# A change to a kernel

A Trainium2 kernel in raw Bass. Each change is traced through the code before it is run; then its result is given, and at the end why.

## The inputs

From the reference program:

~~~python
D_MODEL = 1024
BATCH = 1
SEQ = 256
DEPTH = 2
GRID_W = 64
CTX_LEN = 256
N_MIXERS = 3
EXPAND = 2
D_INNER = EXPAND * D_MODEL
NORM_EPS = 1e-6
RWKV_HEAD = 64
RWKV_HEADS = D_INNER // RWKV_HEAD
RWKV_DECAY_LORA = 64
RWKV_ICLR_LORA = 64
RWKV_VRES_LORA = 32
RWKV_N_MU = 6
RWKV_GN_EPS = 64e-5
HYENA_EMB = 33
HYENA_FILTER_WIDTH = 64
HYENA_SIN_W = 1.0
HYENA_FAST_DECAY = 0.3
HYENA_SLOW_DECAY = 1.5
HYENA_TARGET = 1e-2
HGRN_KEY = 128
HGRN_HEADS = D_INNER // HGRN_KEY
HGRN_VAL = D_INNER // HGRN_HEADS
HGRN_CHUNK = 32
D_MIX = D_MODEL
CHUNK = 128
A_GROUPS = 4
A_WIDTH = D_MIX // 4
A_HEAD = A_WIDTH // A_GROUPS
B_GROUPS = 4
B_WIDTH = D_MIX // 4
CONV_W = 3
C_HEADS = 4
C_WIDTH = D_MIX // 2
C_HEAD = C_WIDTH // C_HEADS
ROPE_BASE = 10000.0
D_PROJ = 2 * A_WIDTH + 3 * B_WIDTH + 4 * C_WIDTH
D_FF = 2816
MACARON = 0.5
EPS = 1e-6
_drawn_inputs = setup_inputs
def setup_inputs(seed=0):
    out = dict(first_inputs(seed))
    for name, value in second_inputs(seed + 1).items():
        if name != "x":
            out[name + "_2"] = value
    return out
def setup_inputs(seed=0):
    import zlib
    import numpy as np
    out = dict(_drawn_inputs(seed))
    spreads = {}
    factors = {'l0_a0': 3.077, 'l0_ln_b': 6.067}
    for name, (base, spread) in spreads.items():
        noise = np.random.default_rng([zlib.crc32(name.encode()), seed]).standard_normal(out[name].shape)
        drawn = base * np.exp(spread * noise) if base else spread * noise
        out[name] = jnp.asarray(drawn.astype(out[name].dtype))
    for name, factor in factors.items():
        out[name] = (out[name] * factor).astype(out[name].dtype)
    return out
~~~

## The kernel

This version passes the check below. Parts that the changes do not touch are left out, as marked.

~~~python
from contextlib import ExitStack
import numpy as np
import concourse.bass as bass
from concourse import mybir
ALU = mybir.AluOpType
# ... lines 6 to 11 stand in the diff
S = 256
NT = S // P
E = 2 * D
ET = E // P
HEAD = 64
LORA = 64
FF = 2816
FT = FF // P
WIDE = 512
EPS = 1e-6
GN_EPS = 64e-5
CH = 64
AW = 256
CW = 512
CHEADS = 4
PROJ = 2 * AW + 3 * AW + 4 * CW
EMB, HW = 33, 64
SLOTS = 4
SMALL = 16 * 14
class Phase:
    def __init__(self, nc, pool):
        self.nc, self.pool, self.used = nc, pool, {}
        self.stack = ExitStack()
    def __enter__(self):
        self.block = self.stack.enter_context(self.nc.Block())
        return self
    def __getitem__(self, name):
        if name not in self.used:
            self.used[name] = self.pool[len(self.used)]
        return self.used[name]
    def __exit__(self, *exc):
        self.stack.__exit__(*exc)
        if exc[0] is None:
            if self.used:
                self.nc.sync.sem_clear(range(self.pool[0].num, self.pool[len(self.used) - 1].num + 1))
            self.nc.all_engine_barrier()
        return False
class Ring:
    def __init__(self, ph, buf):
        self.ph, self.buf, self.pieces = ph, buf, []
        self.counts = [0] * SLOTS
    def load(self, sp, parts, free):
        i = len(self.pieces)
        slot = i % SLOTS
        if i >= SLOTS:
            sp.wait_ge(*free)
        for dst, src in parts(self.buf[:, slot, :]):
            sp.dma_start(dst, src).then_inc(self.ph[f"panel_landed_{slot}"], 16)
            self.counts[slot] += 16
        self.pieces.append(self.counts[slot])
    def wait(self, pe, i):
        pe.wait_ge(self.ph[f"panel_landed_{i % SLOTS}"], self.pieces[i])
        return self.buf[:, i % SLOTS, :]
def chan(v):
    return v.rearrange("(k p) -> p k", p=P)
class Program:
    def __init__(self, nc, ctx, a, out):
        self.nc, self.a, self.out, self.n = nc, a, out, 0
        def sb(name, *shape):
            return ctx.enter_context(nc.sbuf_tensor(name, [P, *shape], F32))
        self.sems = [ctx.enter_context(nc.semaphore(f"s{i}")) for i in range(90)]
        self.psum = ctx.enter_context(nc.psum_tensor("psum", [P, 8, WIDE], F32))
        self.ring = sb("ring", SLOTS, KT * WIDE)
        self.x = sb("x", NT, D)
        self.xn = sb("xn", NT, D)
        self.hT = sb("hT", KT, 2 * S)
# ... lines 78 to 82 left out
        self.gain = sb("gain", KT)
        self.cond = sb("cond", KT, 2)
        self.shift, self.scale = sb("shift", 2, KT), sb("scale", 2, KT)
        self.post = sb("post", D)
# ... lines 87 to 89 left out
    def scratch(self, ctx):
        def sb(*shape):
            self.n += 1
            return ctx.enter_context(self.nc.sbuf_tensor(f"scratch{self.n}", [P, *shape], F32))
        return sb
    def load_start(self):
        nc = self.nc
        with self.phase() as ph:
# ... lines 98 to 108 left out
            def _(act):
# ... lines 110 to 113 left out
                act.activation(self.cond[:, :, :], self.cond[:, :, :], ACT.Silu).then_inc(ph["cond_ready"], 1)
    def norm_dve_stats(self, ph, dve, x, n=NT):
        for t in range(n):
            dve.tensor_tensor_reduce(out=self.xn[:, t, :], in0=x[:, t, :], in1=x[:, t, :], scale=1.0, scalar=0.0,
                                     op0=ALU.mult, op1=ALU.add, accum_out=self.ss[:, t:t + 1]).then_inc(ph["squares"], 1)
        dve.wait_ge(ph["squares"], n)
        dve.tensor_scalar(self.ms[:, 0:n], self.ss[:, 0:n], 1.0 / D, EPS, ALU.mult, ALU.add).then_inc(ph["mean_square"], 1)
    def norm_pool(self, ph, pool, n=NT):
        pool.wait_ge(ph["mean_square"], 1)
        pool.tensor_tensor(self.rstd[:, 0:n], self.ms[:, 0:n], self.half[:, 0:n], ALU.pow).then_inc(ph["rstd_ready"], 1)
    def norm_dve_scale(self, ph, dve, x, n=NT):
# ... lines 125 to 127 left out
    def norm_pe(self, ph, pe, bank=4):
        pe.wait_ge(ph["xn_ready"], NT)
        for k in range(KT):
# ... lines 131 to 133 left out
            mm.then_inc(ph["turned"], 1)
    def norm_act(self, ph, act, scale, bias=None, bank=4, at=0):
        for k in range(KT):
            if k // 2 % 2 == 0:
                act.wait_ge(ph["turned"], (k // 2 + 1) * 2)
                act.activation(self.hT[:, k, at:at + S], self.psum[:, bank + k // 2, k % 2 * S:(k % 2 + 1) * S], ACT.Identity,
                               scale=scale[:, k:k + 1], bias=bias[:, k:k + 1] if bias is not None else 0.0).then_inc(ph["h_even"], 1)
    def norm_dve_turn(self, ph, dve, scale, bias=None, bank=4, at=0):
        for k in range(KT):
            if k // 2 % 2 == 1:
                dve.wait_ge(ph["turned"], (k // 2 + 1) * 2)
                src = self.psum[:, bank + k // 2, k % 2 * S:(k % 2 + 1) * S]
                if bias is None:
                    ins = dve.tensor_scalar(self.hT[:, k, at:at + S], src, scale[:, k:k + 1], None, ALU.mult)
                else:
                    ins = dve.tensor_scalar(self.hT[:, k, at:at + S], src, scale[:, k:k + 1], bias[:, k:k + 1], ALU.mult, ALU.add)
                ins.then_inc(ph["h_odd"], 1)
    def norm_wait(self, ph, eng):
        eng.wait_ge(ph["h_even"], KT // 2)
        eng.wait_ge(ph["h_odd"], KT // 2)
    def mixer(self, l):
        a, psum, hT, ident = self.a, self.psum, self.hT, self.ident
        kp = "a (k p) n -> p (a k) n"
        order = [1280, 1792, 2304, 2816, 0, 512, 1024]
        width = [WIDE] * 6 + [AW]
        with ExitStack() as ctx:
            sb = self.scratch(ctx)
# ... lines 161 to 170 left out
            v, sg = sb(NT, CW), sb(NT, CW)
# ... lines 172 to 179 left out
            with self.phase() as ph:
                ring = Ring(ph, self.ring)
                @ph.block.sync
                def _(sp):
                    for i, (c, w) in enumerate(zip(order, width)):
                        def parts(slot):
                            yield (slot.rearrange("p (k n) -> p k n", n=WIDE)[:, :, 0:w],
                                   a["w_in_2"][bass.ds(l, 1)].rearrange(kp, p=P)[:, :, c:c + w])
                        ring.load(sp, parts, (ph["proj_ready"], [2, 4, 6, 8][i - SLOTS] if i >= SLOTS else 0))
                    for i in range(2):
                        def parts(slot):
                            yield (slot.rearrange("p (k n) -> p k n", n=D),
                                   a["w_out_2"][bass.ds(l, 1)].rearrange(kp, p=P)[:, 4 * i:4 * i + 4, :])
                        ring.load(sp, parts, (ph["proj_ready"], [8, 12][i]))
                @ph.block.scalar
                def _(act):
                    with self.nc.allow_non_contiguous_dma(reason="small vectors"):
                        act.dma_start(self.gain[:, :], a["mix_norm_2"][bass.ds(l, 1)].rearrange("a (k p) -> p (a k)", p=P)).then_inc(ph["gain_in"], 16)
# ... lines 198 to 212 left out
                    self.norm_act(ph, act, self.gain)
                    for t in range(NT):
                        act.wait_ge(ph["proj_ready"], 5 + t)
                        act.activation(v[:, t, :], psum[:, t, :], ACT.Copy).then_inc(ph["v_ready"], 1)
                    for t in range(NT):
                        act.wait_ge(ph["proj_ready"], 7 + t)
                        act.activation(sg[:, t, :], psum[:, 2 + t, :], ACT.Silu).then_inc(ph["gate_ready"], 1)
# ... lines 220 to 223 left out
                    for i in range(3):
                        act.wait_ge(ph["proj_ready"], 11 + i)
                        act.activation(bcx[:, 2 * i:2 * i + 2, :], psum[:, [2, 3, 0][i], :].rearrange("p (c s) -> p c s", c=2), ACT.Copy).then_inc(ph["bcx_ready"], 1)
                @ph.block.gpsimd
                def _(pool):
# ... lines 229 to 231 left out
                    for n, (var_in, out_sem, cnt) in enumerate(((ph["var_a"], ph["rs_a"], 8), (ph["var_c"], ph["rs_c"], 8))):
# ... lines 233 to 235 left out
                def _(dve):
# ... lines 237 to 239 left out
                    self.norm_dve_turn(ph, dve, self.gain)
# ... lines 241 to 272 left out
                    for j in range(8):
                        dve.tensor_scalar(vg[:, j, :], vg[:, j, :], mv[:, j, 0:1], rs[:, j:j + 1], ALU.subtract, ALU.mult).then_inc(ph["va_scaled"], 1)
# ... lines 275 to 306 left out
                    for j in range(8):
                        dve.tensor_scalar(ret[:, j // 4, (j % 4) * P:(j % 4 + 1) * P], rg[j], mv[:, 8 + j, 0:1], rs[:, 8 + j:9 + j],
                                          ALU.subtract, ALU.mult).then_inc(ph["ret_scaled"], 1)
                    dve.wait_ge(ph["gate_ready"], 2)
                    for t in range(NT):
# ... lines 312 to 314 left out
                        dve.tensor_tensor(ret[:, t, :], ret[:, t, :], sg[:, t, :], ALU.mult).then_inc(ph["ret_gated"], 1)
# ... lines 316 to 318 left out
                    for t in range(NT):
                        for n in range(2):
                            dve.wait_ge(ph["out_ready"], 2 * t + n + 1)
                            xs = self.x[:, t, n * WIDE:(n + 1) * WIDE]
                            dve.tensor_tensor(xs, psum[:, 2 * t + n, :], xs, ALU.add).then_inc(ph["x_ready"], 1)
                @ph.block.tensor
                def _(pe):
                    self.norm_pe(ph, pe)
                    self.norm_wait(ph, pe)
                    def panel(i):
                        return ring.wait(pe, i).rearrange("p (k n) -> p k n", n=WIDE)
                    def by_token(i, bank, c0=0, n=WIDE, at=0, one=False):
                        w = panel(i)
                        for t in range(NT):
                            dst = psum[:, bank, at + t * n:at + (t + 1) * n] if one else psum[:, bank + t, :]
                            for k in range(KT):
                                mm = pe.matmul(dst, hT[:, k, t * P:(t + 1) * P], w[:, k, c0:c0 + n], start=(k == 0), stop=(k == KT - 1))
                            if not one or t == NT - 1:
                                mm.then_inc(ph["proj_ready"], 1)
                    def by_channel(i, bank, c0):
                        w = panel(i)
                        for c in range(2):
                            for k in range(KT):
                                mm = pe.matmul(psum[:, bank, c * S:(c + 1) * S], w[:, k, c0 + c * P:c0 + (c + 1) * P], hT[:, k, 0:S],
# ... lines 343 to 389 left out
                    for t in range(NT):
                        for h in range(CHEADS):
                            hs = slice(h * P, (h + 1) * P)
                            mm = pe.matmul(psum[:, 2 + t, hs], pT[:, t, h, :], v[:, t, hs], start=True, stop=(t == 0))
                            if t:
                                mm = pe.matmul(psum[:, 2 + t, hs], qx[:, h, :], kv[:, hs], start=False, stop=True)
                        mm.then_inc(ph["ret_ready"], 1)
                    for t in range(NT):
                        pe.wait_ge(ph["ret_gated"], t + 1)
                        for h in range(CHEADS):
                            mm = pe.transpose(psum[:, 4 + t, h * P:(h + 1) * P], ret[:, t, h * P:(h + 1) * P], ident[:, :])
                        mm.then_inc(ph["yc_turned"], 1)
                    pe.wait_ge(ph["bcx_ready"], 3)
                    pe.wait_ge(ph["va_ready"], 1)
                    pe.wait_ge(ph["ya_ready"], 1)
                    pe.wait_ge(ph["yb_ready"], 1)
                    pe.wait_ge(ph["yc_ready"], 2)
                    w = [ring.wait(pe, 7 + i).rearrange("p (k n) -> p k n", n=D) for i in range(2)]
                    for t in range(NT):
                        for n in range(2):
                            for k in range(KT):
                                mm = pe.matmul(psum[:, 2 * t + n, :], yT[:, k, t * P:(t + 1) * P], w[k // 4][:, k % 4, n * WIDE:(n + 1) * WIDE],
                                               start=(k == 0), stop=(k == KT - 1))
                            mm.then_inc(ph["out_ready"], 1)
    def group_stats(self, ph, dve, groups, bn, mv, var, at, done):
        n = len(groups)
        for j, g in enumerate(groups):
            dve.bn_stats(bn[:, at + j, :], g).then_inc(ph[f"stats_{at}"], 1)
        for j in range(n):
            dve.wait_ge(ph[f"stats_{at}"], j + 1)
            dve.bn_aggr(mv[:, at + j, :], bn[:, at + j, :]).then_inc(ph[f"aggregated_{at}"], 1)
        dve.wait_ge(ph[f"aggregated_{at}"], n)
        dve.tensor_scalar(var[:, at:at + n], mv[:, at:at + n, 1], EPS, None, ALU.add).then_inc(done, 1)
    def finish(self, normed=True):
        x, a = self.x, self.a
        with ExitStack() as ctx:
            gain = ctx.enter_context(self.nc.sbuf_tensor([P, D], F32))
            with self.phase() as ph:
                @ph.block.sync
                def _(sp):
                    if normed:
                        sp.dma_start(gain[:, :], a["final_norm_2"].partition_broadcast(P)).then_inc(ph["gain_in"], 16)
                    for t in range(NT):
                        if normed:
                            sp.wait_ge(ph["y_ready"], t + 1)
                        sp.dma_start(self.out[0, t * P:(t + 1) * P, :], (self.xn if normed else x)[:, t, :]).then_inc(ph["stored"], 16)
                    sp.wait_ge(ph["stored"], 16 * NT)
                if not normed:
                    return
                @ph.block.gpsimd
                def _(pool):
                    self.norm_pool(ph, pool)
                @ph.block.vector
                def _(dve):
                    self.norm_dve_stats(ph, dve, x)
                    dve.wait_ge(ph["rstd_ready"], 1)
                    dve.wait_ge(ph["gain_in"], 16)
                    for t in range(NT):
# ... lines 448 to 463 stand in the diff
                        def parts(slot):
# ... lines 465 to 501 stand in the diff
                            dve.scalar_tensor_tensor(out=self.x[:, t, n * WIDE:(n + 1) * WIDE], in0=psum[:, 4 + 2 * t + n, :],
                                                     scalar=0.5, in1=self.x[:, t, n * WIDE:(n + 1) * WIDE],
                                                     op0=ALU.mult, op1=ALU.add).then_inc(ph["x_ready"], 1)
# ... lines 505 to 536 stand in the diff
            sb = self.scratch(ctx)
            tiles = [sb(P) for _ in range((total + P - 1) // P)]
            with self.phase() as ph:
                @ph.block.sync
                def _(sp):
                    at = n = 0
                    for r in rows:
                        done = 0
                        while done < r.shape[0]:
                            k = min(r.shape[0] - done, P - at % P)
                            sp.dma_start(tiles[at // P][at % P:at % P + k, :], r[done:done + k, :]).then_inc(ph["rows_in"], 16)
                            done, at, n = done + k, at + k, n + 1
                    self.row_loads = n
                @ph.block.tensor
                def _(pe):
                    pe.wait_ge(ph["rows_in"], 16 * self.row_loads)
                    for i, tile in enumerate(tiles):
                        n = min(P, total - i * P)
                        pe.transpose(self.psum[:, i, 0:n], tile[0:n, :], self.ident[0:n, 0:n]).then_inc(ph["rows_turned"], 1)
                @ph.block.vector
                def _(dve):
                    for i in range(len(tiles)):
                        n = min(P, total - i * P)
                        dve.wait_ge(ph["rows_turned"], i + 1)
                        dve.tensor_copy(cols[:, i * P:i * P + n], self.psum[:, i, 0:n]).then_inc(ph["cols_ready"], 1)
    def adaln(self, l, conds):
        a, psum = self.a, self.psum
        with ExitStack() as ctx:
            sb = self.scratch(ctx)
            bias, ada = sb(3 * D), sb(3 * D)
            panels = 3 * D // WIDE
            with self.phase() as ph:
                ring = Ring(ph, self.ring)
                @ph.block.sync
                def _(sp):
                    for j in range(panels):
                        def parts(slot):
                            yield (slot.rearrange("p (k n) -> p k n", n=WIDE),
                                   a["ada_w"][l].rearrange("(k p) n -> p k n", p=P)[:, :, j * WIDE:(j + 1) * WIDE])
                        ring.load(sp, parts, (ph["ada_ready"], j - SLOTS + 1))
                @ph.block.scalar
                def _(act):
                    act.dma_start(bias[0:2, :], a["ada_b"][l].partition_broadcast(2)).then_inc(ph["bias_in"], 16)
                    act.dma_start(self.post[:, :], a["norm_post"][l].partition_broadcast(P)).then_inc(ph["post_in"], 16)
                    with self.nc.allow_non_contiguous_dma(reason="a gain vector"):
                        act.dma_start(self.gain[:, :], chan(a["norm_pre"][l])).then_inc(ph["gain_in"], 16)
                @ph.block.tensor
                def _(pe):
                    for j in range(panels):
                        w = ring.wait(pe, j).rearrange("p (k n) -> p k n", n=WIDE)
                        for k in range(KT):
                            mm = pe.matmul(psum[0:2, j, :], self.cond[:, k, :], w[:, k, :], start=(k == 0), stop=(k == KT - 1))
                        mm.then_inc(ph["ada_ready"], 1)
                    pe.wait_ge(ph["biased"], panels)
                    for k in range(2 * KT):
                        mm = pe.transpose(psum[:, 6, 2 * k:2 * k + 2], ada[0:2, k * P:(k + 1) * P], self.ident[0:2, 0:2])
                    mm.then_inc(ph["ada_turned"], 1)
                    for n in range(2):
                        mm = pe.matmul(psum[:, n, :], self.ones[0:1, :], ada[0:1, 2 * D + n * WIDE:2 * D + (n + 1) * WIDE], start=True, stop=True)
                    mm.then_inc(ph["gate_spread"], 1)
                @ph.block.vector
                def _(dve):
                    dve.wait_ge(ph["bias_in"], 16)
                    for j in range(panels):
                        dve.wait_ge(ph["ada_ready"], j + 1)
                        dve.tensor_tensor(ada[0:2, j * WIDE:(j + 1) * WIDE], psum[0:2, j, :], bias[0:2, j * WIDE:(j + 1) * WIDE], ALU.add).then_inc(ph["biased"], 1)
# ... lines 603 to 605 left out
                    for c in range(conds):
                        dve.tensor_copy(self.shift[:, c, :], cols[:, c, 0:KT]).then_inc(ph["shift_ready"], 1)
                        dve.scalar_tensor_tensor(out=self.scale[:, c, :], in0=cols[:, c, KT:2 * KT], scalar=1.0, in1=self.gain[:, :],
# ... lines 609 to 611 left out
                    for n in range(2):
                        s = slice(n * WIDE, (n + 1) * WIDE)
                        dve.tensor_tensor(self.post[:, s], self.post[:, s], psum[:, n, :], ALU.mult).then_inc(ph["post_ready"], 1)
    def norm_first(self, x, c, at):
        with self.phase() as ph:
            @ph.block.vector
            def _(dve):
                self.norm_dve_stats(ph, dve, x)
                self.norm_dve_scale(ph, dve, x)
                self.norm_dve_turn(ph, dve, self.scale[:, c, :], self.shift[:, c, :], at=at)
# ... lines 622 to 628 left out
            def _(act):
                self.norm_act(ph, act, self.scale[:, c, :], self.shift[:, c, :], at=at)
    def out_first(self, l, uT):
        a, psum = self.a, self.psum
        with self.phase() as ph:
            ring = Ring(ph, self.ring)
            @ph.block.sync
            def _(sp):
                for q in range(ET // 4):
                    def parts(slot):
                        yield (slot.rearrange("p (k n) -> p k n", n=D),
                               a["w_out"][l].rearrange("(k p) n -> p k n", p=P)[:, 4 * q:4 * q + 4, :])
                    ring.load(sp, parts, None)
            @ph.block.tensor
            def _(pe):
                for q in range(ET // 4):
                    w = ring.wait(pe, q).rearrange("p (k n) -> p k n", n=D)
                    for i in range(4):
                        e = 4 * q + i
                        for t in range(NT):
                            for n in range(2):
                                mm = pe.matmul(psum[:, 2 * t + n, :], uT[:, e, t * P:(t + 1) * P], w[:, i, n * WIDE:(n + 1) * WIDE],
# ... lines 651 to 657 left out
            def _(dve):
                o = self.hT[:, :, :].rearrange("p k s -> p (k s)")[:, 0:NT * D].rearrange("p (t d) -> p t d", t=NT)
                for t in range(NT):
                    for n in range(2):
                        dve.wait_ge(ph["out_ready"], 2 * t + n + 1)
                        dve.tensor_copy(o[:, t, n * WIDE:(n + 1) * WIDE], psum[:, 2 * t + n, :]).then_inc(ph["out_copied"], 1)
# ... lines 664 to 672 left out
    def rwkv_mixes(self, mix, lora, cols):
        a, psum, hT = self.a, self.psum, self.hT
        groups = [(0, "r", S), (1, "k", 2 * S), (2, "v", 2 * S), (3, "g", S), (4, "w", 2 * S), (5, "a", 2 * S)]
        with ExitStack() as ctx:
            sb = self.scratch(ctx)
# ... lines 678 to 680 left out
            wl = self.ring[:, 0, 0:KT * 256].rearrange("p (k n) -> p k n", n=256)
            with self.phase() as ph:
# ... lines 683 to 686 left out
                def _(dve):
                    n = 0
                    def diff(dst, other, own):
                        nonlocal n
                        dve.tensor_tensor(dst, other, own, ALU.subtract).then_inc(ph["shifted"], 1)
# ... lines 692 to 696 left out
                    for q in range(4):
                        for k in (2 * q, 2 * q + 1):
                            h, d = hT[:, k, 0:S], xx[:, k, 0:S]
# ... lines 700 to 712 left out
                    for k in range(KT):
                        h, d = hT[:, k, S:2 * S], xx[:, k, S:2 * S]
# ... lines 715 to 721 left out
                    for g, name, w in groups[4:] + groups[:4]:
# ... lines 723 to 725 left out
                        for k in range(KT):
                            dve.scalar_tensor_tensor(out=dst[:, k, 0:w], in0=xx[:, k, 0:w], scalar=cols[:, g * KT + k:g * KT + k + 1],
                                                     in1=hT[:, k, 0:w], op0=ALU.mult, op1=ALU.add).then_inc(ph["mixed"], 1)
# ... lines 729 to 742 left out
    def rwkv_room(self, sb):
        C, XC, BD = self.C, self.XC, self.BD
        room = [self.ring[:, 2:SLOTS, :].rearrange("p s n -> p (s n)"), self.x[:, :, :].rearrange("p t d -> p (t d)")]
        left = [2 * KT * WIDE, NT * D]
        at = [0, 0]
        def carve(*shape):
            n = int(np.prod(shape))
            q = 0 if at[0] + n <= left[0] else 1
            if at[q] + n > left[q]:
                return sb(*shape)[(slice(None),) * (1 + len(shape))]
            v = room[q][:, at[q]:at[q] + n]
            at[q] += n
            names = "abc"[:len(shape)]
            if len(shape) > 1:
                v = v.rearrange(f"p ({' '.join(names)}) -> p {' '.join(names)}", **{c: n for c, n in zip(names, shape)})
# ... lines 758 to 761 left out
        r.w = self.ring[:, 1, :].rearrange("p (k j n) -> p k j n", j=4, n=P)
        bk = self.ring[:, 0, :].rearrange("p (q c n) -> p q c n", q=4, n=BD)
        r.btok, r.ktok = [bk[:, z] for z in range(2)], [bk[:, 2 + z] for z in range(2)]
        r.U = [self.hT[:, 2 * z:2 * z + 2, :].rearrange("p k (c n) -> p (k c) n", n=BD) for z in range(2)]
        r.T = [self.hT[:, 4 + 2 * z:6 + 2 * z, :].rearrange("p k (c n) -> p (k c) n", n=BD) for z in range(2)]
# ... lines 767 to 781 left out
        r.cur, r.ln, r.D = sb(10), sb(2), sb(2, C)
# ... lines 783 to 787 left out
    def rwkv_step(self, r, head, tail, mix, lora, prm, uT):
        a, psum, ident = self.a, self.psum, self.ident
# ... lines 790 to 793 left out
        heads = (slice(0, CH), slice(CH, P))
# ... lines 795 to 806 left out
        with self.phase() as ph:
# ... lines 808 to 825 left out
            def _(pe):
                def project():
# ... lines 828 to 836 left out
                    def rank(what, z, b):
                        zs = slice(LORA * z, LORA * z + LORA)
# ... lines 839 to 956 left out
                if doing_tail:
                    for z in range(2):
# ... lines 959 to 964 left out
                        for q, src in enumerate((r.bbd[z], r.kbd[z])):
# ... lines 966 to 990 left out
            def _(act):
                def take():
                    act.wait_ge(ph["proj_ready"], 1)
                    act.activation(r.K, psum[:, 4, :], ACT.Copy).then_inc(ph["k_ready"], 1)
# ... lines 995 to 1002 left out
                    act.activation(r.Rr, psum[:, 5, 0:S], ACT.Copy).then_inc(ph["r_ready"], 1)
                    act.activation(r.G, psum[:, 5, S:2 * S], ACT.Copy).then_inc(ph["graw_ready"], 1)
# ... lines 1005 to 1017 left out
                if doing_head:
                    for j in range(4):
                        act.wait_ge(ph["b_turned"], j + 1)
                        act.activation(four(r.B[j // 2], j % 2), bank(j), ACT.Copy).then_inc(ph["b_ready"], 1)
                    for m in range(LEVELS):
                        for j in range(4):
# ... lines 1024 to 1027 left out
                            act.activation(four(r.T[z], half), bank((4 if m == 0 else 0) + j), ACT.Copy).then_inc(ph["t_level"], 1)
                    for n in range(C):
                        for z in range(2):
# ... lines 1031 to 1034 left out
                            act.activation(r.Rs[z], psum[:, z, 0:BD], ACT.Copy).then_inc(ph[f"rhs_{z}"], 1)
                        for z in range(2):
                            c = order[z][n]
                            if 0 < n < C - 1:
                                act.activation(r.DS[z], r.St[z], ACT.Copy, scale=r.D[:, z, c:c + 1]).then_inc(ph[f"ds_{z}"], 1)
# ... lines 1040 to 1043 left out
                if doing_tail:
                    act.wait_ge(ph["proj_ready"], 4)
                    act.wait_ge(ph["zeroed"], 1)
                    for h in range(2):
                        act.activation(r.vbd[heads[h], :, h * CH:(h + 1) * CH], chunks(psum[heads[h], 6, :]), ACT.Copy).then_inc(ph["v_ready"], 1)
                    if doing_head:
                        act.wait_ge(ph["bonus_read"], 1)
                    act.activation(r.V, psum[:, 6, 0:S], ACT.Copy).then_inc(ph["v_ready"], 1)
                    for z in range(2):
                        act.wait_ge(ph["l_ready"], 2 * z + 2)
                        act.activation(r.E3[z], r.L[z], ACT.Exp, scale=DECAY).then_inc(ph["e_ready"], 1)
                        act.wait_ge(ph["lex_ready"], z + 1)
                        act.activation(r.E1[z], r.L[z], ACT.Exp, scale=-DECAY).then_inc(ph["e_ready"], 1)
                        act.activation(r.E2[z], r.E2[z], ACT.Exp, scale=-DECAY).then_inc(ph["e_ready"], 1)
                    for q in range(2):
                        act.wait_ge(ph["v_turned"], q + 1)
                        act.activation(four(r.Vt, q), bank(4 + q), ACT.Copy).then_inc(ph["vt_ready"], 1)
# ... lines 1061 to 1063 left out
                if doing_tail:
                    for z in range(2):
                        for q in range(4):
                            act.wait_ge(ph["tok_turned"], 4 * z + q + 1)
                            act.activation(four((r.btok, r.ktok)[q // 2][z], q % 2), bank((4, 5, 7, 2)[q]), ACT.Copy).then_inc(ph["tok_ready"], 1)
            @ph.block.gpsimd
            def _(pool):
# ... lines 1071 to 1085 left out
                for z in range(2):
                    pool.wait_ge(ph["l_ready"], 2 * z + 2)
                    pool.tensor_tensor(r.E2[z], r.L[z], r.sig[z], ALU.subtract).then_inc(ph["lex_ready"], 1)
                    pool.wait_ge(ph["kd_scaled"], z + 1)
                    pool.tensor_tensor(r.kd[z], r.kd[z], r.K, ALU.mult).then_inc(ph["kd_ready"], 1)
                for z in range(2):
# ... lines 1092 to 1102 left out
                    for h in range(2):
                        hs, cs = heads[h], slice(h * CH, (h + 1) * CH)
# ... lines 1105 to 1119 left out
            def _(dve):
# ... lines 1121 to 1149 left out
                if doing_head:
# ... lines 1151 to 1173 left out
                    for n in range(C):
# ... lines 1175 to 1181 left out
                        for z in range(2):
# ... lines 1183 to 1188 left out
                            if n == 0:
                                dve.tensor_scalar(r.St[z], psum[:, z, 2 * BD:3 * BD], r.D[:, z, c:c + 1], None, ALU.mult).then_inc(ph[f"state_{z}"], 1)
                            else:
                                dve.wait_ge(ph[f"ds_{z}"], n)
                                dve.scalar_tensor_tensor(out=r.St[z], in0=psum[:, z, 2 * BD:3 * BD], scalar=r.D[:, z, c:c + 1], in1=r.DS[z],
# ... lines 1194 to 1207 left out
                if doing_head:
                    dve.wait_ge(ph["mean_made"], 1)
                    dve.wait_ge(ph["y_ready"], 2)
                    dve.tensor_tensor(r.yn, r.y, psum[:, 0, 0:S], ALU.subtract).then_inc(ph["centred"], 1)
                    dve.wait_ge(ph["centred"], 1)
                    dve.tensor_tensor(r.y, r.yn, r.yn, ALU.mult).then_inc(ph["squared"], 1)
                if doing_tail:
                    dve.wait_ge(ph["kk_ready"], 1)
                    dve.wait_ge(ph["zeroed"], 2 if doing_head else 8)
                    for z in range(2):
                        dve.wait_ge(ph["e_ready"], 3 * z + 3)
                        for h in range(2):
                            hs, cs = heads[h], slice(h * CH, (h + 1) * CH)
# ... lines 1221 to 1224 left out
                        dve.tensor_copy(r.D[:, z, :], chunks(r.E1[z])[:, :, CH - 1 if z == 0 else 0]).then_inc(ph["ar_laid"], 1)
# ... lines 1226 to 1261 left out
    def rwkv_layer(self):
# ... lines 1263 to 1265 left out
        with ExitStack() as ctx:
            u_dram = self.nc.dram_tensor("u_scratch", [P, ET, S], F32, kind="Internal").ap()
            with ExitStack() as inner:
                sb = self.scratch(inner)
# ... lines 1270 to 1272 left out
                def rows(name):
                    v = a[name]
                    if len(v.shape) == 2:
# ... lines 1276 to 1279 left out
                with ExitStack() as early:
                    ctx_x = self.scratch(early)(NT, D)
                    with self.phase() as ph:
                        @ph.block.sync
                        def _(sp):
                            sp.dma_start(ctx_x[:, :, :], a["ctx"][0].rearrange("(t p) d -> p t d", p=P)).then_inc(ph["ctx_in"], 16)
# ... lines 1286 to 1289 left out
                with ExitStack() as cst:
                    sb = self.scratch(cst)
# ... lines 1292 to 1310 left out
            uT = self.scratch(ctx)(ET, S)
# ... lines 1312 to 1318 left out
    def hyena_hidden(self, hdn):
        a, psum = self.a, self.psum
# ... lines 1321 to 1323 left out
        with ExitStack() as ctx:
            sb = self.scratch(ctx)
            z, w1, w23 = sb(S), sb(W), sb(2, W)
            b, turns = sb(4), sb(S)
            with self.phase() as ph:
                @ph.block.sync
                def _(sp):
                    sp.dma_start(z[0:EMB, :], a["k_pos"]).then_inc(ph["hidden_in"], 16)
                    sp.dma_start(w1[0:EMB, :], a["l1_f_w1"]).then_inc(ph["hidden_in"], 16)
                    for j, name in enumerate(("l1_f_w2", "l1_f_w3")):
                        sp.dma_start(w23[0:W, j, :], a[name]).then_inc(ph["hidden_in"], 16)
                    with self.nc.allow_non_contiguous_dma(reason="64-element vectors"):
                        for j, name in enumerate(("l1_f_b1", "l1_f_b2", "l1_f_b3", "l1_sin_freq")):
# ... lines 1337 to 1367 left out
    def hyena_tiles(self, i, U, hdn, prm, dft, idft, uT):
        a, psum, hT, ident = self.a, self.psum, self.hT, self.ident
        with ExitStack() as ctx:
            sb = self.scratch(ctx)
# ... lines 1372 to 1379 left out
            w = self.ring[:, :, :].rearrange("p s (k j n) -> p s k j n", j=4, n=P)
            COL = (2, 1, 0, 3)
            assert U <= SLOTS
            with self.phase() as ph:
# ... lines 1384 to 1396 left out
                def _(pe):
                    def piece(u, j):
# ... lines 1399 to 1404 left out
                        for k in range(KT):
                            mm = pe.matmul(psum[:, bank, (j % 2) * S:(j % 2 + 1) * S], w[:, u, k, j, :], hT[:, k, 0:S], start=(k == 0), stop=(k == KT - 1))
# ... lines 1407 to 1448 left out
                def _(act):
                    def load(u):
                        if u >= U:
                            return
                        b, d = 2 * (u % 2), u % 2
                        act.wait_ge(ph["edges"], 2)
                        act.wait_ge(ph["proj_ready"], 4 * u + 2)
                        if u >= 2:
                            act.wait_ge(ph["tile_done"], u - 1)
                        act.activation(pad[d][:, 0:2, 1:S + 1], psum[:, b, :].rearrange("p (j s) -> p j s", j=2), ACT.Copy).then_inc(ph["copied"], 1)
                        act.wait_ge(ph["proj_ready"], 4 * u + 4)
                        act.activation(pad[d][:, 2, 1:S + 1], psum[:, b + 1, 0:S], ACT.Copy).then_inc(ph["copied"], 1)
                        act.activation(gate[d][:, :], psum[:, b + 1, S:2 * S], ACT.Silu).then_inc(ph["copied"], 1)
                    load(0)
                    for u in range(U):
                        act.wait_ge(ph["ut_made"], u + 1)
                        act.activation(ut[u % 2][:, :, :], psum[:, 5, 0:S].rearrange("p (t n) -> p t n", t=NT), ACT.Copy).then_inc(ph["ut_ready"], 1)
# ... lines 1466 to 1468 left out
                        act.activation(AB[:, :, :], psum[:, 6, :].rearrange("p (q s) -> p q s", q=2), ACT.Copy).then_inc(ph["ab_ready"], 1)
# ... lines 1470 to 1472 left out
                        act.activation(Yf[:, :, :], psum[:, 4, :].rearrange("p (q n) -> p q n", q=4), ACT.Copy).then_inc(ph["yf_ready"], 1)
                        load(u + 1)
# ... lines 1475 to 1479 left out
                def _(dve):
# ... lines 1481 to 1483 left out
                    for u in range(U):
# ... lines 1485 to 1493 left out
                        dve.tensor_tensor(fdif[:, :, :], hw[:, :, 1, :], hw[:, :, 0, :], ALU.subtract).then_inc(ph["fdif_ready"], 1)
# ... lines 1495 to 1519 left out
                        dve.tensor_tensor(Y[:, 1, :], m2[:, 0, :], m1[:, 1, :], ALU.subtract).then_inc(ph["spectrum_ready"], 1)
# ... lines 1521 to 1531 left out
    def hyena_layer(self):
# ... lines 1533 to 1536 left out
        with ExitStack() as ctx:
            sb = self.scratch(ctx)
            uT = sb(ET, S)
            with ExitStack() as inner:
                sb = self.scratch(inner)
                prm, hdn = sb(13 * ET), sb(S)
                dft, idft = sb(NT, 2 * S), sb(4, S)
                def rows(name):
                    v = a[name]
                    if len(v.shape) == 2:
# ... lines 1547 to 1560 left out
def build(nc, a, out, parts=("first", "second")):
    with ExitStack() as ctx:
        prog = Program(nc, ctx, a, out)
        prog.load_start()
        if "rwkv" in parts or "first" in parts:
            prog.rwkv_layer()
        if "hyena" in parts or "first" in parts:
            prog.hyena_layer()
        if "second" in parts or "ffn" in parts or "mixer" in parts:
            with nc.Fori(0, 2 if "second" in parts else 1) as l:
                if "mixer" not in parts:
                    prog.ffn(l, "ffn1_norm_2", "ffn1_w_gate_2", "ffn1_w_up_2", "ffn1_w_down_2")
                if "ffn" not in parts:
                    prog.mixer(l)
                if "second" in parts:
                    prog.ffn(l, "ffn2_norm_2", "ffn2_w_gate_2", "ffn2_w_up_2", "ffn2_w_down_2")
        prog.finish("second" in parts)
# ... lines 1578 to 1593 left out
    before = np.stack([j[:, None] < j[None, :], j[:, None] > j[None, :]])
# ... lines 1595 to 1624 left out
_INS = ["x", "c", "ctx", "c_ctx", "ada_w", "ada_b", "norm_pre", "norm_post", "w_out",
# ... lines 1626 to 1630 left out
def kernel(**inputs):
# ... lines 1632 to 1636 left out
    for name, v in {**given, **constants()}.items():
        arrays[f"in_{name}"] = v
        a[name] = nc.dram_tensor(f"in_{name}", v.shape, mybir.dt.from_np(v.dtype), kind="ExternalInput").ap()
    out = nc.dram_tensor("out_0", (1, S, D), F32, kind="ExternalOutput").ap()
# ... lines 1641 to 1643 left out
~~~

## The check

Each version is built for the chip and then run in the instruction-level simulator with its race detector on. The run must end, and the outputs must be finite and agree with the reference within bounds. A version can fail by a data race, a semaphore race, a deadlock, NaN or inf, wrong values, a read of memory that it has not written, or a refusal by the build. The simulator fills memory that was never written with NaN and refuses most reads of bytes that still belong to an earlier tile.

## Change 1, to the kernel above

~~~diff
--- before.py
+++ after.py
@@ -6,6 +6,7 @@
 ACT = mybir.ActivationFunctionType
 AX = mybir.AxisListType
 F32 = mybir.dt.float32
+F32R = mybir.dt.float32r
 P = 128
 D = 1024
 KT = D // P
@@ -448,16 +449,22 @@
                         dve.scalar_tensor_tensor(out=self.xn[:, t, :], in0=x[:, t, :], scalar=self.rstd[:, t:t + 1], in1=gain[:, :],
                                                  op0=ALU.mult, op1=ALU.mult).then_inc(ph["y_ready"], 1)
     def ffn(self, l, norm, wg, wu, wd):
-        a = self.a
-        psum, hT = self.psum, self.hT
+        a, psum = self.a, self.psum
         kp = "a (k p) n -> p (a k) n"
+        GRAN, BUFS = D, 4
+        panels, per = FF // S, KT * WIDE // GRAN
+        granules = panels * per + FT
         with ExitStack() as ctx:
-            hid = ctx.enter_context(self.nc.sbuf_tensor([P, FT, S], F32))
-            sg = ctx.enter_context(self.nc.sbuf_tensor([P, 2, S], F32))
+            def split_pair(*shape):
+                self.n += 1
+                return [ctx.enter_context(self.nc.sbuf_tensor(f"part{self.n}{c}", [P, *shape], F32R)) for c in "hl"]
+            w_hi, w_lo = split_pair(BUFS, GRAN)
+            h_hi, h_lo = split_pair(KT, S)
+            hid_hi, hid_lo = split_pair(FT, S)
+            sb = self.scratch(ctx)
+            sg, hid = sb(2, S), sb(2, S)
             with self.phase() as ph:
                 ring = Ring(ph, self.ring)
-                panels = FF // S
-                dn = 4
                 @ph.block.sync
                 def _(sp):
                     for j in range(panels):
@@ -465,37 +472,71 @@
                             slot = slot.rearrange("p (k n) -> p k n", n=WIDE)
                             for w, o in ((wg, 0), (wu, S)):
                                 yield slot[:, :, o:o + S], a[w][bass.ds(l, 1)].rearrange(kp, p=P)[:, :, j * S:(j + 1) * S]
-                        ring.load(sp, parts, (ph["pair_ready"], 2 * (j - SLOTS + 1)))
-                    for q, f0 in enumerate(range(0, FT, dn)):
-                        n = min(dn, FT - f0)
+                        ring.load(sp, parts, (ph["w_split"], per * (j - SLOTS + 1)))
+                    for q, f0 in enumerate(range(0, FT, per)):
+                        n = min(per, FT - f0)
                         def parts(slot):
                             yield (slot[:, 0:n * D].rearrange("p (k n) -> p k n", n=D),
                                    a[wd][bass.ds(l, 1)].rearrange(kp, p=P)[:, f0:f0 + n, :])
-                        i = panels + q - SLOTS
-                        ring.load(sp, parts, (ph["pair_ready"], 2 * (i + 1)) if i < panels else (ph["down_used"], i - panels + 1))
+                        ring.load(sp, parts, (ph["w_split"], per * (panels + q - SLOTS + 1)))
                 @ph.block.scalar
                 def _(act):
                     with self.nc.allow_non_contiguous_dma(reason="a gain vector"):
                         act.dma_start(self.gain[:, :], a[norm][bass.ds(l, 1)].rearrange("a (k p) -> p (a k)", p=P)).then_inc(ph["gain_in"], 16)
+                    def round_weights(g):
+                        w = ring.wait(act, g // per)
+                        if g >= BUFS:
+                            act.wait_ge(ph["w_used"], g - BUFS + 1)
+                        act.activation(w_hi[:, g % BUFS, :], w[:, g % per * GRAN:(g % per + 1) * GRAN], ACT.Copy).then_inc(ph["w_rounded"], 1)
+                    round_weights(0)
                     act.wait_ge(ph["gain_in"], 16)
-                    self.norm_act(ph, act, self.gain)
-                    for f in range(FT):
-                        act.wait_ge(ph["pair_ready"], f + 1)
-                        if f >= 2:
-                            act.wait_ge(ph["hid_ready"], f - 1)
-                        act.activation(sg[:, f % 2, :], psum[:, f % 4, 0:S], ACT.Silu).then_inc(ph["silu_ready"], 1)
+                    for k in range(KT):
+                        act.wait_ge(ph["turned"], (k // 2 + 1) * 2)
+                        act.activation(h_hi[:, k, :], psum[:, 4 + k // 2, k % 2 * S:(k % 2 + 1) * S], ACT.Copy, scale=self.gain[:, k:k + 1]).then_inc(ph["h_rounded"], 1)
+                    for g in range(1, granules):
+                        j = g // per - 2
+                        if g % per == per - 1 and 0 <= j < panels:
+                            act.wait_ge(ph["w_used"], per * (j + 1))
+                            if j:
+                                act.wait_ge(ph["hid_made"], 2 * j)
+                            for i in range(2):
+                                act.activation(sg[:, i, :], psum[:, j % 2 * 4 + 2 * i, 0:S], ACT.Silu).then_inc(ph["silu_ready"], 1)
+                        round_weights(g)
                 @ph.block.gpsimd
                 def _(pool):
                     self.norm_pool(ph, pool)
                 @ph.block.vector
                 def _(dve):
+                    def rest_of_weights(g):
+                        dve.wait_ge(ph["w_rounded"], g + 1)
+                        w = self.ring[:, g // per % SLOTS, g % per * GRAN:(g % per + 1) * GRAN]
+                        dve.tensor_tensor(w_lo[:, g % BUFS, :], w, w_hi[:, g % BUFS, :], ALU.subtract).then_inc(ph["w_split"], 1)
                     self.norm_dve_stats(ph, dve, self.x)
                     self.norm_dve_scale(ph, dve, self.x)
+                    rest_of_weights(0)
                     dve.wait_ge(ph["gain_in"], 16)
-                    self.norm_dve_turn(ph, dve, self.gain)
-                    for f in range(FT):
-                        dve.wait_ge(ph["silu_ready"], f + 1)
-                        dve.tensor_tensor(hid[:, f, :], sg[:, f % 2, :], psum[:, f % 4, S:2 * S], ALU.mult).then_inc(ph["hid_ready"], 1)
+                    for k in range(KT):
+                        dve.wait_ge(ph["h_rounded"], (k // 2 + 1) * 2)
+                        dve.scalar_tensor_tensor(out=h_lo[:, k, :], in0=psum[:, 4 + k // 2, k % 2 * S:(k % 2 + 1) * S], scalar=self.gain[:, k:k + 1],
+                                                 in1=h_hi[:, k, :], op0=ALU.mult, op1=ALU.subtract).then_inc(ph["h_split"], 1)
+                    for g in range(1, granules):
+                        j = g // per - 2
+                        if g % per == per - 1 and 0 <= j < panels:
+                            for i in range(2):
+                                f = 2 * j + i
+                                dve.wait_ge(ph["silu_ready"], f + 1)
+                                if j:
+                                    dve.wait_ge(ph["hid_split"], f - 1)
+                                dve.tensor_tensor(hid[:, i, :], sg[:, i, :], psum[:, j % 2 * 4 + 2 * i + 1, 0:S], ALU.mult).then_inc(ph["hid_made"], 1)
+                            for i in range(2):
+                                f = 2 * j + i
+                                dve.wait_ge(ph["hid_made"], f + 1)
+                                dve.tensor_copy(hid_hi[:, f, :], hid[:, i, :]).then_inc(ph["hid_rounded"], 1)
+                            for i in range(2):
+                                f = 2 * j + i
+                                dve.wait_ge(ph["hid_rounded"], f + 1)
+                                dve.tensor_tensor(hid_lo[:, f, :], hid[:, i, :], hid_hi[:, f, :], ALU.subtract).then_inc(ph["hid_split"], 1)
+                        rest_of_weights(g)
                     for t in range(NT):
                         for n in range(2):
                             dve.wait_ge(ph["down_ready"], 2 * t + n + 1)
@@ -505,32 +546,40 @@
                 @ph.block.tensor
                 def _(pe):
                     self.norm_pe(ph, pe)
-                    self.norm_wait(ph, pe)
                     for j in range(panels):
-                        w = ring.wait(pe, j).rearrange("p (k n) -> p k n", n=WIDE)
-                        for i in range(S // P):
-                            f = j * (S // P) + i
-                            if f >= 4:
-                                pe.wait_ge(ph["hid_ready"], f - 3)
-                            for o in (0, S):
-                                for k in range(KT):
-                                    mm = pe.matmul(psum[:, f % 4, o:o + S], w[:, k, o + i * P:o + (i + 1) * P], hT[:, k, 0:S],
-                                                   start=(k == 0), stop=(k == KT - 1))
-                            mm.then_inc(ph["pair_ready"], 1)
-                    for q, f0 in enumerate(range(0, FT, dn)):
-                        w = ring.wait(pe, panels + q).rearrange("p (k n) -> p k n", n=D)
-                        n_f = min(dn, FT - f0)
-                        for i in range(n_f):
-                            f = f0 + i
-                            pe.wait_ge(ph["hid_ready"], f + 1)
-                            for t in range(NT):
-                                for n in range(2):
-                                    mm = pe.matmul(psum[:, 4 + 2 * t + n, :], hid[:, f, t * P:(t + 1) * P],
-                                                   w[:, i, n * WIDE:(n + 1) * WIDE], start=(f == 0), stop=(f == FT - 1))
-                                    if f == FT - 1:
-                                        mm.then_inc(ph["down_ready"], 1)
-                        if q < (FT + dn - 1) // dn - 1:
-                            mm.then_inc(ph["down_used"], 1)
+                        for q in range(per):
+                            g = j * per + q
+                            hi, lo = (w[:, g % BUFS, :].rearrange("p (k n) -> p k n", n=WIDE) for w in (w_hi, w_lo))
+                            pe.wait_ge(ph["w_split"], g + 1)
+                            if q == 0 and j >= 2:
+                                pe.wait_ge(ph["hid_made"], 2 * (j - 1))
+                            for kk in range(2):
+                                k = 2 * q + kk
+                                if j == 0:
+                                    pe.wait_ge(ph["h_split"], k + 1)
+                                for i in range(2):
+                                    for o in (0, S):
+                                        at = slice(o + i * P, o + (i + 1) * P)
+                                        for n, (w, h) in enumerate(((hi, h_hi), (hi, h_lo), (lo, h_hi))):
+                                            mm = pe.matmul(psum[:, j % 2 * 4 + 2 * i + o // S, 0:S], w[:, kk, at], h[:, k, :],
+                                                           start=(k == 0 and n == 0), stop=(k == KT - 1 and n == 2))
+                            mm.then_inc(ph["w_used"], 1)
+                    for f in range(FT):
+                        g = panels * per + f
+                        pe.wait_ge(ph["w_split"], g + 1)
+                        pe.wait_ge(ph["hid_split"], f + 1)
+                        if f == 0:
+                            pe.wait_ge(ph["h_split"], KT)
+                        for t in range(NT):
+                            for n in range(2):
+                                ws = slice(n * WIDE, (n + 1) * WIDE)
+                                for m, (h, w) in enumerate(((hid_hi, w_hi), (hid_hi, w_lo), (hid_lo, w_hi))):
+                                    mm = pe.matmul(psum[:, 4 + 2 * t + n, :], h[:, f, t * P:(t + 1) * P], w[:, g % BUFS, ws],
+                                                   start=(f == 0 and m == 0), stop=(f == FT - 1 and m == 2))
+                                if f == FT - 1:
+                                    mm.then_inc(ph["down_ready"], 1)
+                        if f < FT - 1:
+                            mm.then_inc(ph["w_used"], 1)
     def turn_rows(self, rows, cols):
         total = sum(r.shape[0] for r in rows)
         with ExitStack() as ctx:
~~~

### Trace

1. Diff in order.
   - Header: adds `F32R`.
   - Allocations: `w_hi/w_lo` (4 buffers of 1024), `h_hi/h_lo`, `hid_hi/hid_lo`, `sg`, and a two-entry `hid`.
   - Sync: ring slots are freed by `w_split`.
   - Scalar: `round_weights`, `h_hi` from banks 4-7, and Silu of panel j at granule 4(j+2)+3.
   - Vector: `w_lo`, `h_lo`, the `hid` product and its split.
   - Tensor: three products per term, with gate/up in banks `j % 2 * 4 + 2 * i + o // S`. Down goes to banks 4-7, signalled by `w_used` and `down_ready`.

2. Sizes. `panels` = 2816/256 = 11 and `per` = 8·512/1024 = 4. `granules` = 44 + 22 = 66. Ring pieces number 11 + 6 = 17, and `g // per` for g = 44..65 gives pieces 11..16, the last holding two granules. All indices fit.

3. Space and operands. The new tensors take 32 + 16 + 44 + 4 = 96 KiB per partition. The printed persistent ones take ring 64, x 8, xn 8, hT 16 and post 4 KiB, 100 in all. That is 196 KiB against about 208 usable; the other persistent tensors are partly left out, and those printed are small. `ACT.Copy` with a [P,1] scale already occurs in the recurrence (`r.DS[z]`). `h_lo` takes one PSUM tensor and one SBUF tensor, within the one-PSUM-input limit that the Trainium skill gives for VectorE. Each matmul output is 256 or 512 fp32, at most one bank. Nothing here refuses.

4. Ring reuse. Could a load overwrite a slot still being read? Piece 4 waits `w_split` ≥ 4. Granule 3's subtract is the last reader of piece 0, and it follows `w_rounded` ≥ 4, so Scalar's reads are done too. Piece 16 waits 4·13 = 52, granules 0..51, which covers piece 12 in the same slot. Ordered.

5. Weight buffers. `round_weights(4)` waits `w_used` ≥ 1, posted by granule 0's last matmul. PE completes matmuls in program order, so all of that granule's reads are finished. `w_lo` of granule 4 follows `w_rounded` ≥ 5, hence the same release. Granule 65 waits 62; increments total 65, since only the last down granule omits one. Both counts are reachable.

6. Input halves. Scalar reads bank 4 after `turned` ≥ 2. Vector reads it only after `h_rounded` ≥ 2, when both Scalar reads of the bank are complete. The two engines therefore use different banks at any moment. PE waits `h_split` ≥ k+1 during j = 0, so `h_split` has reached 8 before panel 1 writes banks 4-7. This handover closes.

7. The `sg` and `hid` buffers. Silu of panel j waits `hid_made` ≥ 2j, so the previous products have consumed `sg`. The product for f waits `hid_split` ≥ f−1, which covers f−2's subtract, and its `hid_hi` copy was waited for earlier through `hid_rounded`. Vector-to-Vector dependencies carry semaphores, as the Trainium skill's page on DVE perf modes requires.

8. Deadlock question at panel 2. PE granule 8 waits `hid_made` ≥ 2. Scalar reaches g = 11 after `round_weights(10)`, which needs `w_used` ≥ 7, and its Silu then needs only 4. Vector reaches its g = 11 after granule 10's split. Neither needs granule 8, so progress holds. The same spacing holds in the middle: panel 6 waits 10, made at g = 27, which Scalar can reach with `w_used` 23.

9. Gate/up bank reuse. Panel 2 reuses banks 0-3 after `hid_made` 2, meaning panel 0 was read by Scalar and Vector. Panel 9 reuses 4-7 after 16 (panel 7). Panel 10 uses 0-3 after `2 * (j - 1)` = 18, so panel 8 is done. Panel 9's results, f = 18 and 19, still lie in banks 4-7 then.

10. First down granule, f = 0, g = 44. It writes `psum[:, 4 + 2 * t + n, :]` with `start=True`: banks 4-7, over panel 9's results. What orders that after panel 9's reads, which would be `hid_made` ≥ 20?
   - `pe.wait_ge(ph["w_split"], 45)`: Vector posts this at g = 44, before its panel 9 work at g = 4·11+3 = 47.
   - `pe.wait_ge(ph["hid_split"], 1)`: satisfied since g = 11.
   - `pe.wait_ge(ph["h_split"], KT)`: satisfied since panel 0, so it adds nothing.
   - Earlier in PE's queue, the strongest hidden-state wait is `hid_made` ≥ 18.

   None covers panel 9.

11. Could the other side close it? Scalar's Silu of panel 9 at g = 47 waits `w_used` ≥ 40 and `hid_made` ≥ 18. Before it, `round_weights(46)` waits `w_used` ≥ 43. Neither places the read before granule 44's matmuls. Vector's read of banks 5 and 7 follows that Silu, equally unordered with PE. Scalar may often get there first because PE still has granule 43 to run, but that is timing only. Banks 4-7 therefore have a PE write unordered with a Scalar read and a Vector read. The same-bank accesses of two engines also meet the Trainium skill's PSUM rule on collisions.

12. Remaining places. Panel 10 is in banks 0-3, read at g = 51, and down does not touch those. Down f = 21 at g = 65 waits `hid_split` ≥ 22, produced at g = 51. The residual add follows `down_ready` per bank. Each semaphore printed in full has one incrementing engine and counts upward.

13. Weighing: build, deadlock and initialisation checks show no fault. The handover of banks 4-7 from panel 9 to the down projection lacks an ordering wait; the `h_split` wait there concerns a long-finished use. The forecast is a data race on PSUM. Wrong values would follow if PE actually arrived first, while the missing order exists on every schedule.

Verdict before the run: it fails with a data race (chance of passing: 4 in 100).

### Result

The version failed with a data race.

~~~text
PsumBankConflict: PSUM bank conflict (core 0): PE WRITE(psum) and the earlier Activation READ(psum) both use PSUM bank 4, partitions 0-31, and nothing orders them: the earlier instruction is Activation instruction #1492 and engine PE is only synchronized with Activation instructions through #1489.
Prior Instruction I-4976 : ACT Activation wait:S[s11]>=18 out=[dt.float32@scratch88_set:[[512, 128], [1, 256]]] in=[dt.float32@psum_set+2048:[[4096, 128], [1, 256]], 0, 1, 0] func=ActivationFunctionType.Silu  update:S[s10]++1
Current Instruction I-6500 :  PE Matmult wait:S[s16]>=8 out=[dt.float32@psum_set+2048:[[4096, 128], [1, 512]]] in=[dt.float32r@part85h_set:[[4096, 128], [1, 512]], dt.float32r@part87h_set:[[5632, 128], [1, 128]]] start_tensor_calc=True stop_tensor_calc=False tile_size=(128, 128) tile_position=(0, 0) 
~~~

## Trying a fix

Steps 10 and 11 found it: I-4976 is panel 9's Silu (`S[s11]>=18`) on bank 4; I-6500 is the first down matmul, whose `S[s16]>=8` is the stale `h_split` wait. Replacing that wait with `hid_made` at 20 covers banks 4 to 7.

~~~diff
--- before.py
+++ after.py
@@ -570,5 +570,5 @@
                         pe.wait_ge(ph["hid_split"], f + 1)
                         if f == 0:
-                            pe.wait_ge(ph["h_split"], KT)
+                            pe.wait_ge(ph["hid_made"], 2 * (panels - 1))
                         for t in range(NT):
                             for n in range(2):
~~~

Count 20 means Vector has multiplied f = 18 and 19, each after its Silu, so both engines have left banks 4 to 7. The new risk is a deadlock: those products come at g = 47, behind `round_weights(46)`, which needs `w_used` 43, and a Silu needing 40. Granules 0 to 43 supply both, so none waits for granule 44. What remains is numeric error or a later fault that the stop hid. Chance of passing: 88 in 100.

The patched version passed the check.

The run confirms that the wait of 20 removes the reported conflict without a deadlock, and that the outputs agree with the reference; the patched version was not run on a chip. The patch cures the fault: the new wait follows the reads of all four banks. It also makes the first down matmul, on bank 4, wait for the reads of banks 5 to 7, which that bank alone does not need. No other printed place needs mending.

## Why change 1 failed

The deciding rule is from the Trainium skill's page on PSUM: order two engines by bank and quadrant. Before the change gate and up used `psum[:, f % 4, ...]`, banks 0-3, away from the down projection's. On a chip, overlapping accesses raise `PSUM_COLLISION` and can corrupt reads, and an early `start` would overwrite panel 9, so a run could end with an error or wrong values; that was not run.

The trace in hindsight. The forecast was right. Step 10 decided it by testing each of PE's waits at g = 44 against `hid_made` 20, and step 11 ruled out Scalar's side; both hold. The space sum in step 3 rested partly on left-out tensors; the patched version keeps the same allocations, so the build accepts them. The Vector reads of banks 5 and 7 in step 11 were unordered too; the message does not name them, and the same repair line covers them.

To carry over. When a change spreads a producer over PSUM banks that a later phase also writes, check that the later phase's first write to each bank is ordered after the reads of that bank's last tenant, not only after those of an earlier one whose count was met long before.
